# A change to a kernel

A Trainium2 kernel in raw Bass. Each change is traced through the code before it is run; then its result is given, and at the end why.

## The inputs

From the reference program:

~~~python
D_MODEL = 2048
BATCH = 1
SEQ = 256
DEPTH = 1
DEC_BATCH = 8
DEC_SEQ = 4
PAST_LEN = 1024
PAGE_SIZE = 128
HEAD_DIM = 64
MIX_A = D_MODEL // 2
H_A = MIX_A // HEAD_DIM
DIL_GROUPS = ((128, 1), (512, 4), (2048, 16))
WIN_MAX = 2048
N_BUCKETS = 32
MAX_DISTANCE = 2048
MIX_B = D_MODEL - MIX_A
H_B = 4
DV_B = MIX_B // H_B
DK_B = DV_B // 2
KEY_B = H_B * DK_B
GATE_RANK = 16
GATE_TAU = 16.0
GLA_CHUNK = 16
D_FF = ((8 * D_MODEL // 3 + 255) // 256) * 256
CONV_W = 3
EPS = 1e-6
ATTN_SCALE = HEAD_DIM ** -0.5
SPLIT_SIZES = (MIX_A, MIX_A, MIX_A, KEY_B, KEY_B, MIX_B, MIX_B, GATE_RANK)
IN_COLS = sum(SPLIT_SIZES)
kernel_name = 'hybrid_dilated_gla_convffn_step'
_drawn_inputs = setup_inputs
def setup_inputs(seed: int = 0) -> dict:
    key = jax.random.key(seed)
    ks = jax.random.split(key, 25)
    nrm = lambda i, shape, scale: scale * jax.random.normal(ks[i], shape, jnp.float32)
    gain = lambda i, shape: 1.0 + nrm(i, shape, 0.05)
    wbuf = min(WIN_MAX, PAST_LEN)
    return {
        'x_prompt': nrm(0, (BATCH, SEQ, D_MODEL), 1.0),
        'x_sample': nrm(1, (DEC_BATCH, DEC_SEQ, D_MODEL), 1.0),
        'cache_k_win': nrm(2, (DEPTH, DEC_BATCH, wbuf, H_A, HEAD_DIM), 1.0),
        'cache_v_win': nrm(3, (DEPTH, DEC_BATCH, wbuf, H_A, HEAD_DIM), 1.0),
        'state_gla': nrm(4, (DEPTH, DEC_BATCH, H_B, DK_B, DV_B), 1.0),
        'state_conv': nrm(5, (DEPTH, DEC_BATCH, CONV_W - 1, D_FF), 1.0),
        'c_prompt': nrm(6, (BATCH, D_MODEL), 1.0),
        'c_sample': nrm(7, (DEC_BATCH, D_MODEL), 1.0),
        'rel_bias': nrm(8, (N_BUCKETS, H_A), 0.5),
        'norm1_g': gain(9, (DEPTH, D_MODEL)),
        'norm2_g': gain(10, (DEPTH, D_MODEL)),
        'w_ada': nrm(11, (DEPTH, D_MODEL, 6 * D_MODEL), 0.5 * D_MODEL ** -0.5),
        'b_ada': nrm(12, (DEPTH, 6 * D_MODEL), 0.02),
        'w_in': nrm(13, (DEPTH, D_MODEL, IN_COLS), D_MODEL ** -0.5),
        'q_norm_g': gain(14, (DEPTH, HEAD_DIM)),
        'k_norm_g': gain(15, (DEPTH, HEAD_DIM)),
        'w_gate2': nrm(16, (DEPTH, GATE_RANK, KEY_B), GATE_RANK ** -0.5),
        'b_gate2': nrm(17, (DEPTH, KEY_B), 0.1),
        'a_out_g': gain(18, (DEPTH, HEAD_DIM)),
        'gla_out_g': gain(19, (DEPTH, DV_B)),
        'w_out': nrm(20, (DEPTH, D_MODEL, D_MODEL), D_MODEL ** -0.5),
        'w_up': nrm(21, (DEPTH, D_MODEL, 2 * D_FF), D_MODEL ** -0.5),
        'conv_w': nrm(22, (DEPTH, CONV_W, D_FF), CONV_W ** -0.5),
        'conv_b': nrm(23, (DEPTH, D_FF), 0.02),
        'w_down': nrm(24, (DEPTH, D_FF, D_MODEL), D_FF ** -0.5),
    }
def setup_inputs(seed=0):
    import zlib
    import numpy as np
    out = dict(_drawn_inputs(seed))
    spreads = {}
    factors = {'q_norm_g': 5.875, 'a_out_g': 5.344, 'gla_out_g': 8.0, 'conv_b': 27.297}
    for name, (base, spread) in spreads.items():
        noise = np.random.default_rng([zlib.crc32(name.encode()), seed]).standard_normal(out[name].shape)
        drawn = base * np.exp(spread * noise) if base else spread * noise
        out[name] = __import__('jax').numpy.asarray(drawn.astype(out[name].dtype))
    for name, factor in factors.items():
        out[name] = (out[name] * factor).astype(out[name].dtype)
    return out
~~~

## The kernel

This version passes the check below. Parts that the changes do not touch are left out, as marked.

~~~python
import math
from contextlib import ExitStack
import concourse.bass as bass
import numpy as np
from concourse import mybir
F32 = mybir.dt.float32
F32R = mybir.dt.float32r
ACT = mybir.ActivationFunctionType
ALU = mybir.AluOpType
AX_X = mybir.AxisListType.X
P = 128
D = 2048
SEQ = 256
NB, TS = 8, 4
NS = NB * TS
TOK = SEQ + NS
ROW = 320
# ... lines 18 to 36 left out
BUFS, CHUNK = 4, 1024
# ... lines 38 to 41 left out
CK = FAR + PAST // 2
KT = CK // P
# ... lines 44 to 58 left out
def constants():
    parts = []
# ... lines 61 to 94 left out
    rows = np.concatenate([prompt.reshape(-1, D), sample.reshape(-1, D)], 0)
    return np.ascontiguousarray(rows.reshape(-1, KD, P).transpose(2, 1, 0))
def vector_columns(v):
    rows = [v[n].reshape(-1, P) for n in ("norm1_g", "norm2_g", "b_ada")]
# ... lines 99 to 122 left out
    last = k[:, :, 4].transpose(0, 3, 6, 5, 1, 4, 2)
    return np.ascontiguousarray(np.concatenate([last.reshape(NB // 2, 2, P, 1024), near.reshape(NB // 2, 8, P, 1024)], 1))
def value_units(cache):
    v = cache[0][:, POSITIONS].reshape(NB // 2, 2, KT, P, 1024).transpose(0, 2, 1, 3, 4)
    return np.ascontiguousarray(v.reshape(NB // 2, 2 * KT, P, 1024))
# ... lines 128 to 135 left out
        self.sem, self.names, self.at = sem, names, 0
    def step(self, name):
        assert self.names[self.at] == name, (self.names[self.at], name)
        self.at = (self.at + 1) % len(self.names)
        return self.sem, 1
    def upto(self, name, turn=0):
        return self.sem, (turn + 1) * len(self.names) + self.names.index(name) + 1
def build(nc, a, o, bias_rows):
    ctx = ExitStack()
    with ctx:
        def sb(name, shape):
            return ctx.enter_context(nc.sbuf_tensor(name, shape, F32))
        def sem(name):
            return ctx.enter_context(nc.semaphore(name))
        def sbr(name, shape, within=ctx):
            return within.enter_context(nc.sbuf_tensor(name, shape, F32R))
        with ExitStack() as parts:
            parts.enter_context(nc.sbuf_tensor("before_v_parts", [P, 2560], F32))
            v_parts = sbr("v_parts", [P, DV], parts)[:, :]
        ring = sb("ring", [P, SLOTS, SLOT])
        xT = sb("xT", [P, KD, TOK])
        with ExitStack() as parts:
# ... lines 158 to 164 stand in the diff
        c32 = sb("c32", [P, KD, 32])
        modT = sb("modT", [P, 6 * KD, NC9])
        with ExitStack() as parts:
            kd_parts = sbr("kd_parts", [P, P], parts)[:, :]
        with ExitStack() as parts:
            new_rows = parts.enter_context(nc.sbuf_tensor("new_rows", [P, 2048], F32))[:, :]
            new_rows = new_rows.rearrange("p (h c) -> p h c", h=2)[0:NS, :, 0:512]
        gates = sb("gates", [P, 1024])
        kv_rows = gates[:, 0:512].rearrange("p (a c) -> p a c", a=4)
# ... lines 174 to 180 stand in the diff
            hlo = sbr("hlo", [P, KD, ROW], parts)[:, :, 0:TOK]
            whi = sbr("whi", [P, BUFS, CHUNK], parts)
            wlo = sbr("wlo", [P, BUFS, CHUNK], parts)
        rows_hi_lo = sb("rows_hi_lo", [P, 2 * KD * ROW])
        weights_hi_lo = sb("weights_hi_lo", [P, 2 * BUFS * CHUNK])
        ps = ctx.enter_context(nc.psum_tensor("ps", [P, 8, 512], F32))
        def cview(name, rows=P):
# ... lines 188 to 190 left out
        causal, causal_s, own_batch = cview("causal"), cview("causal_s", NS), cview("own_batch")
        sum_groups = cview("sum_groups")
        projf = proj[:, :, :].rearrange("p n c -> p (n c)")
        open_rows = [projf[:, c:c + 2048].rearrange("p (k c) -> p k c", k=4) for c in (4608, 6656)]
        cond = projf[:, 8704:8704 + KD * NC9].rearrange("p (k c) -> p k c", k=KD)
        c0, cn = CONST_LAYOUT["hot_p"][0], CONST_LAYOUT["mult_s"]
        temp = projf[:, 4608:4608 + cn[0] + cn[1] - c0]
# ... lines 198 to 200 left out
        relb = projf[:, 11300:11316]
        rel_rows = projf[:, 11328:11456]
        sq1 = [projf[:, t:t + 2 * TOK].rearrange("p (n c) -> p n c", n=2) for t in (8864, 9440, 10016, 10592, 11520, 12096)]
        sq1[4:4] = [work[:, t:t + 2 * TOK].rearrange("p (n c) -> p n c", n=2) for t in (0, 944)]
        sq2 = [work[:, t:t + 2 * TOK].rearrange("p (n c) -> p n c", n=2) for t in (0, 944)]
        lead_rows = [ring[:, :, 2048:2560], projf[:, 40 * TOK:40 * TOK + 2048].rearrange("p (k c) -> p k c", k=4)]
# ... lines 207 to 215 stand in the diff
        pr0 = 24 * TOK
        sqqk, prob = scratch(44 * TOK, 2, TOK), scratch(pr0, 2, 384)
        rsqk, probT = scratch(46 * TOK, 2, TOK), scratch(pr0 + 768, 2, 384)
        qkst = scratch(pr0 + 1536, 2, TOK)
        q_back = qkst[:, 0, :]
# ... lines 221 to 229 stand in the diff
            return s0[:, b // 2, b % 2, :]
        zb, ex, rso = work[:, 0:288], work[:, 288:576], work[:, 576:864]
        keep_g = work[:, 864:1152]
        qe, ke = work[:, 1152:1184], work[:, 1184:1216]
        attS = work[0:NS, 1216:1248]
        cumz = projf[:, 1152:1441]
        qp = projf[:, 1442:1698]
        ki = [projf[:, t:t + 256] for t in (1698, 1954, 6304, 6560)]
        att_rows = projf[:, 1698:2082]
        rb = projf[:, 2210:2219]
        dec = projf[:, 2220:2228]
        vbr = projf[:, 3456:4224].rearrange("p (t c) -> p t c", t=3)
        attT = projf[:, 4224:4608]
        kd = projf[:, 5760:6048]
        stp = projf[:, 6048:6304]
# ... lines 245 to 249 left out
        sqo = projf[:, 12544:13120].rearrange("p (j c) -> p j c", j=2)
        kdr = projf[:, 13120:13504].rearrange("p (t c) -> p t c", t=3)
        glrT = projf[:, 13504:13792]
        wg2 = qkS
        actT = projf[:, 0:KF * TOK].rearrange("p (n c) -> p n c", n=KF)
        tail = projf[:, KF * TOK:48 * TOK]
        gate_rows = projf[:, KD * TOK:KD * TOK + 4 * D].rearrange("p (l c) -> p l c", l=4)
        GW = 2 + SEQ + NB * 6
        gpad = work[:, 0:4 * GW].rearrange("p (n c) -> p n c", n=4)
# ... lines 259 to 267 stand in the diff
        gate_in = [sem(f"gate_slab_in{s}") for s in range(4)]
        lead_in = [sem(f"lead_slab_in{s}") for s in range(2)]
        first_in = [sem(f"first_slab_in{s}") for s in range(4)]
        fill_c, fill_warm = sem("condition_zeroed"), sem("warm_rows_filled")
        open_in = [sem(f"opening_slab_in{s}") for s in range(2)]
# ... lines 273 to 277 left out
        used = sem("chunks_used")
# ... lines 279 to 283 left out
        con_in, c_in, vec_in, rel_in, temp_in, gates_in, vrow_in = (
            sem(n) for n in ("con_in", "c_in", "vec_in", "rel_in", "temp_in", "gates_in", "vrow_in"))
# ... lines 286 to 288 left out
        k_out, v_out = sem("new_keys_out"), sem("v_rows_out")
# ... lines 290 to 295 left out
        PT_ = st("prep_tensor", "bias_p", "bias_s")
        PV_ = st("prep_vector", "zero_rel", "rel_rows", "bias_p", "bias_s0", "bias_s")
# ... lines 298 to 317 left out
        TT = st("pair_tensor", "v_rows", "scores", "probT", "out")
# ... lines 319 to 324 left out
        SO = st("sample_output_tensor", "probT", *(f"t{t}" for t in range(KT)), "v", "oT")
# ... lines 326 to 331 left out
        BV = st("late_ada_vector", "mod0", "mod1")
# ... lines 333 to 338 left out
        RG = st("gla_gated", "o")
# ... lines 340 to 350 left out
        FZ = st("first_fills", "keep", "zero_qd", "zero")
# ... lines 352 to 354 left out
        CH_IN, CH_OUT, CH_UP, CH_DOWN = 0, 96, 128, 304
# ... lines 356 to 426 left out
        LATE_AT = [24 + r // 2 * 4 for r in range(32)]
# ... lines 428 to 459 left out
        def late(name, G):
            return f"{name}{G % 2}", G // 2
        def head_pair(i, j):
            return 4 * (j // 2) + 2 * (i % 2) + j % 2
        def up_chunk(i, j):
# ... lines 465 to 475 stand in the diff
            return bass.AP(v.tensor, v.offset, [list(v.ap[0]), [apart, 2], [1, 512]])
        def unit_landed(x):
            return unit_in[x % HOMES], 16 * (x // HOMES + 1)
        def key_place(g, n):
            return 20 * g + (n + 2) % 10
# ... lines 481 to 484 left out
        block = ctx.enter_context(nc.Block())
        @block.sync
        def _(sp):
# ... lines 488 to 517 left out
            def out_half(w):
                n, c = out_chunk(2 * w)
                sp.wait_ge(lo_done, CH_OUT + 2 * w - 2)
                half_load(w_out, c // 2, n, out_slab(w)[0])
            def last_load(z):
                src = w_ada[:, z % KD, D * LATE_CHUNKS[2 + z // KD]:D * LATE_CHUNKS[2 + z // KD] + D]
                spare, at, _ = last_home(z)
                if z >= 4 and z not in (KD + 2, KD + 5):
                    sp.wait_ge(raw_used, RAW_OUT + z - (5 if z in (KD + 3, KD + 4) else 4) + 1)
                if spare:
                    sp.dma_start(gate_rows[:, at, :], src).then_inc(gate_in[at], 16)
                else:
                    sp.dma_start(ring[:, at, 0:D], src).then_inc(full[at], 16)
# ... lines 531 to 559 left out
            ada_load(10)
            sp.wait_ge(*NT[0].upto("s7"))
            ada_load(11)
            lead_load(4)
            lead_load(5)
            def unit_used(x):
# ... lines 566 to 585 stand in the diff
                src = a["cache_k_win"][g, k] if k < 10 else a["cache_v_win"][g, k - 10]
                sp.dma_start(unit_home(x), src.rearrange("p (h c) -> p h c", h=2)).then_inc(unit_in[x % HOMES], 16)
            def cache_loads(lo, hi):
                for x in range(lo, hi):
                    cache_load(x)
            asks = [(2 * w - 5.3, in_load, w) for w in range(4, 48)]
# ... lines 592 to 621 stand in the diff
            for _, ask, which in sorted(ends, key=lambda ask: ask[0]):
                ask(which)
            half = D_FF // 256
            columns = [0, half, 1, half + 1]
            for s in (0, 2):
                sp.wait_ge(lo_done, CH_UP - 2 + s)
# ... lines 628 to 631 left out
            for z in range(22, 26):
                last_load(z)
# ... lines 634 to 636 left out
            last_load(26)
            last_load(27)
# ... lines 639 to 642 left out
            last_load(28)
            last_load(29)
            half_loads(w_up, columns, CH_UP + 16, range(1, 3))
            last_load(30)
            last_load(31)
# ... lines 648 to 662 left out
        def _(pool):
# ... lines 664 to 673 left out
            pool.dma_start(gates[:, :], a["gates"]).then_inc(gates_in, 16)
# ... lines 675 to 689 left out
            with pool.Fori(0, PAIRS // 2) as i:
                for j in range(2):
# ... lines 692 to 700 left out
                    pool.dma_start(o["new_k"][bass.ds(p, 1)].rearrange("a p c -> p (a c)"), qkst[:, 1]).then_inc(k_out, 16)
                    pool.wait_ge(*TV.upto("vrows", p))
                    pool.sem_inc(pool_turns, 1)
                    cols = bass.ds(p * P, P)
                    vo = o["new_v_p"].rearrange("(t s) c -> s t c", s=P)
                    pool.dma_start(vo[:, :, cols], vrows).then_inc(v_out, 16)
                    pool.dma_start(o["new_v_s"][:, cols], vrows_s).then_inc(v_out, 16)
            pool.wait_ge(v_out, 256)
            pool.wait_ge(*TT.upto("out", PAIRS - 1))
            pool.wait_ge(*BT.upto(*late("turn", 1)))
            pool.dma_start(new_rows, o["new_v_s"].rearrange("t (h c) -> t h c", h=2)).then_inc(vrow_in, 16)
            pool.wait_ge(*OL.upto("l3"))
            pool.dma_start(history.rearrange("p n b r -> p (n b r)"), a["state_conv"].rearrange("p n c -> p (n c)")
                           ).then_inc(hist_in, 16)
            pool.wait_ge(*FV.upto("last", 10))
            pool.dma_start(o["new_conv"], last_taps).then_inc(conv_out, 16)
            for i in range(4):
                for h in range(2 if i < 3 else 1):
                    pool.wait_ge(*DV_.upto(f"u{h}", i))
# ... lines 720 to 722 left out
        def _(pe):
            mm, turn = nc.tensor.matmul, nc.tensor.transpose
            for s_ in (PT_, *NT, AT, BT, GT, TS_, TT, SB, SO, RT, OT):
                pe.sem_inc(s_.sem, len(s_.names))
            pe.sem_inc(used, BUFS)
            def biases():
                pe.wait_ge(temp_in, 32)
                pe.wait_ge(rel_in, 64)
                mm(ps[0:H_A, 6, :], relb[0:NBUCK, :], tview("hot_p", NBUCK), start=True,
                   stop=True).then_inc(*PT_.step("bias_p"))
                pe.wait_ge(*PV_.upto("rel_rows"))
                pe.wait_ge(*AF.upto("mod", 0))
                mm(ps[:, 5, :], rel_rows, tview("hot_s", P)[:, 0:512], start=True, stop=True)
                pe.wait_ge(*AA.upto("rows_a", 0))
                mm(ps[:, 3, 0:160], rel_rows, tview("hot_s", P)[:, 512:672], start=True,
                   stop=True).then_inc(*PT_.step("bias_s"))
            def idle_products(bank, n, rows=con):
                for _ in range(n):
                    mm(ps[:, bank, 0:256], rows[:, 0:P], rows[:, 0:256], start=True, stop=True)
            def norm_sum(norm, n):
                pe.wait_ge(*(NQ[norm].upto("a6") if n == 6 else NA[norm].upto("q7")))
                squares = sq2[n % 2] if norm else sq1[0 if n == 6 else 7]
                for k in range(2):
                    last = mm(ps[:, 4, 0:TOK], ones, squares[:, k, :], start=(n + k == 6), stop=(n + k == 8))
# ... lines 747 to 762 left out
            def early_slab(s):
                i, half = s // 8, s // 4 % 2
                if s == 8:
                    pe.wait_ge(*PV_.upto("bias_s"))
# ... lines 767 to 772 left out
            def early_turn(i, half):
                pe.wait_ge(*AA.upto("rows_b" if half else "rows_a", i))
                if half == 0:
                    pe.wait_ge(*AV.upto("mod", i - 1))
# ... lines 777 to 797 left out
            def late_ada(r):
                G = r // KD
# ... lines 800 to 802 left out
                if r % KD == 0:
                    pe.wait_ge(*BS.upto(*late("rows", G - 1)))
                    pe.wait_ge(*BV.upto(*late("mod", G - 1)))
# ... lines 806 to 811 left out
            def late_turn(G):
                pe.wait_ge(*BS.upto(*late("rows", G)))
                pe.wait_ge(*BV.upto(*late("mod", G - 1)))
# ... lines 815 to 819 left out
            def first_units():
                for j in range(8):
# ... lines 822 to 830 left out
                    last.then_inc(used, 1)
# ... lines 832 to 834 left out
            def unit(bank, u, chunks, between):
                for c in range(4):
# ... lines 837 to 843 left out
                    last.then_inc(used, 1)
                    between(c)
            def half_chunk(j):
# ... lines 847 to 861 left out
                last.then_inc(used, 1)
# ... lines 863 to 871 left out
            def in_chunk(j):
# ... lines 873 to 888 left out
                elif c == 0:
                    for t in range(2):
                        if n == 22 and t:
                            pe.wait_ge(*BV.upto(*late("mod", 1)))
# ... lines 893 to 902 left out
                last.then_inc(used, 1)
            def gate_rank():
                pe.wait_ge(gates_in, 16)
                pe.wait_ge(*AV.upto("mod", 3))
# ... lines 907 to 926 left out
            def head(h, r):
                if r == 0:
# ... lines 929 to 931 left out
                    mm(ps[:, 7, 0:TOK], wg2[:, P * h:P * h + P], glrT, start=True, stop=True).then_inc(*RT.step("z"))
# ... lines 933 to 944 left out
                if r == 4:
                    pe.wait_ge(*RV.upto("ki0", h))
                    mm(ps[0:NS, 7, 384:384 + NS], ke, qe_own, start=True, stop=True).then_inc(*RT.step("att_s"))
# ... lines 948 to 953 left out
                    turn(ps[0:NS, 4, SEQ:SEQ + P], kd[:, SEQ:TOK], ident).then_inc(*RT.step("kdrows"))
                if r == 5:
# ... lines 956 to 960 left out
                    mm(ps[:, 4, 0:DV], kdr[:, 1, :], vbr[:, 1, :], start=False, stop=True).then_inc(*RT.step("state"))
# ... lines 962 to 992 left out
            def pair(p, r):
# ... lines 994 to 999 left out
                if r == 2:
# ... lines 1001 to 1007 left out
                    last.then_inc(*TT.step("v_rows"))
# ... lines 1009 to 1014 left out
                    last.then_inc(*TT.step("scores"))
                if r == 4:
# ... lines 1017 to 1020 left out
                    last.then_inc(*TT.step("probT"))
                if r == 5:
# ... lines 1023 to 1030 left out
                    last.then_inc(*TT.step("out"))
            def out_product(m):
# ... lines 1033 to 1035 left out
                pe.wait_ge(lo_done, CH_OUT + m + 1)
                if m == 0:
                    pe.wait_ge(*OL.upto("l0"))
                    pe.wait_ge(tile_v, kept(22))
                    pe.wait_ge(*BV.upto(*late("mod", 1)))
# ... lines 1041 to 1056 left out
                last.then_inc(used, 1)
# ... lines 1058 to 1082 left out
            def query(g, i, j):
                return qd[g % 2][:, 32 * (4 * i + j):32 * (4 * i + j) + 32]
            def scores(g, n):
                if n == 8:
                    pe.wait_ge(*SQ.upto("qd", g))
# ... lines 1088 to 1092 left out
                if n < 8:
                    for i in range(4):
                        last = mm(ps[32 * i:32 * i + 32, 4, 256 * (n // 4):256 * (n // 4) + 256], query(g, i, n % 4),
                                  keys[:, i // 2, 256 * (i % 2):256 * (i % 2) + 256], start=(n % 4 == 0), stop=(n % 4 == 3))
                else:
                    for j in (2 * (n - 8), 2 * (n - 8) + 1):
                        for i in range(4):
                            last = mm(ps[32 * i:32 * i + 32, 5, 0:P], query(g, i, j), keys[:, j % 2, P * i:P * i + P],
                                      start=(j == 0), stop=(j == 3))
                last.then_inc(*SB.step(f"s{n}"))
            def new_scores(g):
                for j in range(4):
                    for i in range(4):
                        mm(ps[32 * i:32 * i + 32, 5, P:P + NS], query(g, i, j), kS[:, head_pair(i, j), :],
                           start=(j == 0), stop=(j == 3))
            def probabilities(g):
                pe.wait_ge(*SV.upto("norm", g))
                pe.wait_ge(*SU.upto("out", g - 1))
                for t in range(KT):
                    turn(ps[:, 6 + t // 4, P * (t % 4):P * (t % 4) + P], sc[:, P * t:P * t + P], ident)
                turn(ps[0:NS, 7, P:2 * P], sc[:, CK:CK + NS], ident).then_inc(*SO.step("probT"))
            def values(g):
                pe.wait_ge(*SA.upto("probT", g))
                pe.wait_ge(vrow_in, 16)
                for t in range(KT):
                    for b in range(2):
                        pe.wait_ge(*unit_landed(value_place(g, t, b)))
                    for i in range(4):
                        rows, at = slice(32 * i, 32 * i + 32), 256 * (i % 2)
                        v_rows = unit_home(value_place(g, t, i // 2))[:, :, at:at + 256]
                        last = mm(ps[rows, 7, :], sT[:, t, rows], v_rows, start=(t == 0), stop=False)
                    last.then_inc(*SO.step(f"t{t}"))
                for i in range(4):
                    rows, at = slice(32 * i, 32 * i + 32), 256 * (i % 2)
                    last = mm(ps[rows, 7, :], sT[0:NS, KT, rows], new_rows[:, :, at:at + 256], start=False, stop=True)
                last.then_inc(*SO.step("v"))
            def output(g):
                pe.wait_ge(*SA.upto("orow", g))
                for j in range(4):
                    last = turn(ps[:, 6, P * j:P * j + P], orow[:, P * j:P * j + P], ident)
                last.then_inc(*SO.step("oT"))
            def head_sums(n):
                pe.wait_ge(*OA.upto(f"sq{n}"))
                if n:
                    pe.wait_ge(*OV.upto("ms0"))
                for k in range(4):
                    last = mm(ps[:, 4 + k, 0:TOK], halves, proj[:, 8 + 4 * n + k, :], start=True, stop=True)
# ... lines 1140 to 1203 left out
            for i in range(4):
                for kg in range(4):
                    for h in range(2):
# ... lines 1207 to 1210 left out
                        for kc in range(3):
# ... lines 1212 to 1225 left out
                            last.then_inc(used, 1)
        @block.scalar
        def _(act):
# ... lines 1229 to 1266 left out
            def hi(i, j, slabs, chunks, turn=16, n=CHUNK, loads=None):
# ... lines 1268 to 1270 left out
                act.wait_ge(used, i * turn + (chunks + j + 1))
                f(whi[:, j % BUFS, 0:n], ring[:, s % SLOTS, n * (at % 2):n * (at % 2) + n],
                  ACT.Copy).then_inc(hi_done, 1)
            def in_hi(j):
# ... lines 1275 to 1279 left out
                act.wait_ge(used, CH_IN + j + 1)
                if j < HALVED:
                    f(whi[:, j % BUFS, :], ring[:, slot, CHUNK * (j % 2):CHUNK * (j % 2) + CHUNK], ACT.Copy).then_inc(hi_done, 1)
# ... lines 1283 to 1286 left out
            def late_rows(G):
                act.wait_ge(raw_used, RAW_ADA2 + KD * G + KD)
                act.wait_ge(*BT.upto(*late("turn", G - 1)))
                if G == 0:
                    act.wait_ge(*AT.upto("turn_b", 3))
                f(mrow[:, :], ps[:, (3, 3, 5, 6)[G], :], ACT.Copy).then_inc(*BS.step(f"rows{G % 2}"))
            def spent(i, chunks, j):
                act.wait_ge(used, i * 16 + (chunks + BUFS + j))
            def ada_rows(i, half):
                act.wait_ge(raw_used, 8 * i + 4 * half + 4)
                act.wait_ge(*AT.upto("turn_a" if half else "turn_b", i - 1 + half))
                f(mrow[:, :], ps[:, 7 if half else 3, :], ACT.Copy).then_inc(*AA.step("rows_b" if half else "rows_a"))
# ... lines 1299 to 1304 left out
            def half_copy(j, r):
                act.wait_ge(tile_done, 3 * j + r + 1)
                if j >= 2:
                    act.wait_ge(*PV_.upto("bias_s"))
# ... lines 1309 to 1325 left out
            def early_copy(j):
                act.wait_ge(used, CH_IN + BUFS + j + 1)
                act.wait_ge(tile_a, j)
                f(proj[:, UNITS[CHUNKS[j][0]], :], ps[:, early_banks(j)[0], 0:TOK], ACT.Copy).then_inc(tile_a, 1)
            def tile_copy(n):
                act.wait_ge(used, CH_IN + BUFS + 4 * n + 4)
# ... lines 1332 to 1342 left out
            def last_silus():
                act.wait_ge(used, CH_IN + BUFS + CH_OUT)
# ... lines 1345 to 1353 left out
            def head(h, r):
# ... lines 1355 to 1361 left out
                if r == 3:
# ... lines 1363 to 1374 left out
                    f(vbr[0:NS, 2, :], ps[0:NS, 6, 0:256], ACT.Copy).then_inc(*RA.step("vrows"))
# ... lines 1376 to 1395 left out
            def pair(p, r):
# ... lines 1397 to 1409 left out
                if r == 5:
                    act.wait_ge(*TT.upto("probT", p))
                    act.wait_ge(*TT.upto("out", p - 1))
                    f(probT, ps[:, 6:8, 0:384], ACT.Copy).then_inc(*TA.step("probT"))
            def gated_hi(k):
                act.wait_ge(*RG.upto("o", k))
                if k == 0:
                    act.wait_ge(used, CH_IN + BUFS + CH_OUT - 1)
                f(hhi[:, 8 + 2 * k:10 + 2 * k, :], proj[:, 40 + 2 * k:42 + 2 * k, :], ACT.Copy).then_inc(*OG.step(f"h{k}"))
            def out_hi(m):
                slot, landed = out_slab(m // 2)
                act.wait_ge(full[slot], landed)
                act.wait_ge(used, CH_OUT + m + (3 if 2 <= m < 14 else 1))
# ... lines 1423 to 1425 left out
            for j in range(HALVED - 3, LAST):
# ... lines 1427 to 1444 left out
                if j - 1 in LATE_AT[KD - 1::KD]:
                    late_rows(LATE_AT.index(j - 1) // KD)
# ... lines 1447 to 1456 left out
                for p in range(PAIRS):
                    pair(p, j - pair_at(p))
                    if gates_now and j == pair_at(p) + 5 and j < CH_OUT:
# ... lines 1460 to 1465 left out
            def softmax(g):
                act.wait_ge(*SV.upto("max", g))
                f(sc, sc, ACT.Exp, bias=stat[:, 0:1], accum_out=stat[:, 1:2]).then_inc(*SA.step("exp"))
            def probabilities(g):
                act.wait_ge(*SO.upto("probT", g))
                act.wait_ge(*SO.upto("v", g - 1))
                f(sT[:, 0:4, :].rearrange("p t c -> p (t c)"), ps[:, 6, :], ACT.Copy)
                f(sT[:, 4, :], ps[:, 7, 0:P], ACT.Copy)
                f(sT[0:NS, 5, :], ps[0:NS, 7, P:2 * P], ACT.Copy).then_inc(*SA.step("probT"))
# ... lines 1475 to 1480 stand in the diff
            out_hi(1)
            for g in range(NB // 2):
                softmax(g)
                out_hi(3 * g + 2)
                probabilities(g)
# ... lines 1486 to 1530 left out
            def act_parts(c, wait):
                act.wait_ge(used, wait)
# ... lines 1533 to 1567 left out
            def down_hi(i, j):
# ... lines 1569 to 1573 left out
                act.wait_ge(used, i * 24 + (CH_DOWN + j + 1))
# ... lines 1575 to 1590 left out
        def _(dve):
# ... lines 1592 to 1594 left out
            v.memset(mrow[:, :], 1.0).then_inc(fill_warm, 1)
# ... lines 1596 to 1608 left out
            def biases():
                dve.wait_ge(*PT_.upto("bias_p"))
                v.tensor_tensor(btab, ps[0:H_A, 6, :], tview("mult_p", H_A), ALU.add).then_inc(*PV_.step("bias_p"))
                dve.wait_ge(*PT_.upto("bias_s"))
                ms = tview("mult_s", P)
                v.tensor_tensor(bias_s[:, 0:512], ps[:, 5, :], ms[:, 0:512], ALU.add)
                v.tensor_tensor(bias_s[:, 512:CK], ps[:, 3, 0:P], ms[:, 512:CK], ALU.add).then_inc(*PV_.step("bias_s0"))
                new = ps[:, 3, P:P + NS].rearrange("p (a c) -> p a c", a=1).to_broadcast([P, 4, NS])
                v.tensor_tensor(bias_s[:, CK:].rearrange("p (g c) -> p g c", g=4), new,
                                ms[:, CK:].rearrange("p (g c) -> p g c", g=4), ALU.add).then_inc(*PV_.step("bias_s"))
            def lo(i, j, chunks, turn=16, n=CHUNK):
# ... lines 1620 to 1622 left out
                v.tensor_tensor(wlo[:, j % BUFS, 0:n], ring[:, s % SLOTS, n * (at % 2):n * (at % 2) + n],
                                whi[:, j % BUFS, 0:n].bitcast(F32), ALU.subtract).then_inc(lo_done, 1)
            def out_lo(m):
                slot = out_slab(m // 2)[0]
                dve.wait_ge(hi_done, CH_OUT + m + 1)
# ... lines 1628 to 1634 left out
            def late_mod(G):
# ... lines 1636 to 1638 left out
                dve.wait_ge(*BT.upto(*late("turn", G)))
                v.tensor_tensor(modT[:, t:t + KD, :], src, bias.to_broadcast([P, KD, NC9]),
                                ALU.add).then_inc(*BV.step(f"mod{G % 2}"))
            def spent(i, chunks, j):
                dve.wait_ge(used, i * 16 + (chunks + BUFS + j))
            def mod(i):
# ... lines 1645 to 1648 left out
                last.then_inc(*AV.step("mod"))
# ... lines 1650 to 1704 left out
            def norm_group(j):
                dve.wait_ge(*AV.upto("mod", j))
# ... lines 1707 to 1735 left out
            def half_mod(z):
# ... lines 1737 to 1741 left out
                last.then_inc(*(AV if z else AF).step("mod"))
            def half_norm(z):
                k0 = 2 * z
                scaled, moved = (NF, NF) if z else (NS_[0], NG[0])
                dve.wait_ge(*(AV if z else AF).upto("mod", 0))
# ... lines 1747 to 1759 left out
            def in_lo(j):
                slot = in_slab(j // 2)[0]
                if j < HALVED:
                    dve.wait_ge(hi_done, CH_IN + j + 1)
                    v.tensor_tensor(wlo[:, j % BUFS, :], ring[:, slot, CHUNK * (j % 2):CHUNK * (j % 2) + CHUNK],
                                    whi[:, j % BUFS, :].bitcast(F32), ALU.subtract).then_inc(lo_done, 1)
# ... lines 1766 to 1782 left out
            def half_copy(j, r):
                if r < 3:
                    dve.wait_ge(tile_done, 3 * j + r + 1)
                else:
                    dve.wait_ge(used, CH_IN + BUFS + j + 1)
# ... lines 1788 to 1812 left out
            def early_copy(j):
                dve.wait_ge(used, CH_IN + BUFS + j + 1)
# ... lines 1815 to 1824 left out
            def tile_copy(n):
                dve.wait_ge(used, CH_IN + BUFS + 4 * n + 4)
# ... lines 1827 to 1830 left out
            def keep_ones():
# ... lines 1832 to 1836 left out
                v.memset(kept[:, :, 0:1], 0.0).then_inc(*FZ.step("keep"))
            def head(h, r):
# ... lines 1839 to 1851 left out
                if r == 2:
# ... lines 1853 to 1855 left out
                    dve.wait_ge(*FZ.upto("keep"))
# ... lines 1857 to 1900 left out
                if r == 6:
                    dve.wait_ge(*RT.upto("att_turned", h))
                    v.tensor_tensor(attT, ps[:, 7, 0:384], causal, ALU.mult).then_inc(*RV.step("att"))
                    v.tensor_tensor(attS, ps[0:NS, 7, 384:384 + NS], causal_s, ALU.mult).then_inc(*RV.step("att_s"))
# ... lines 1905 to 1931 left out
            def gate(n):
# ... lines 1933 to 1935 left out
                v.tensor_tensor(out, out, proj[:, 32 + 2 * h:34 + 2 * h, :], ALU.mult).then_inc(*RG.step("o"))
            pg = proj[:, :, :].rearrange("p (g n) c -> p g n c", n=8)
            def pair(p, r):
# ... lines 1939 to 1947 left out
                if r == 2:
                    dve.wait_ge(*TA.upto("rs", p))
                    if p:
                        dve.wait_ge(k_out, 16 * p)
# ... lines 1952 to 1960 left out
                if r == 3:
                    dve.wait_ge(*TT.upto("scores", p))
# ... lines 1963 to 1977 left out
                    dve.wait_ge(*TT.upto("v_rows", p))
                    if p:
                        dve.wait_ge(v_out, 32 * p)
                    v.tensor_copy(vrows, ps[:, 7, 0:256].rearrange("p (t c) -> p t c", t=2))
                    v.tensor_copy(vrows_s, ps[0:NS, 7, 256:384]).then_inc(*TV.step("vrows"))
                    dve.wait_ge(*TA.upto("exp", p))
                    v.reciprocal(stat[:, 8:12], stat[:, 4:8]).then_inc(*TV.step("recip"))
# ... lines 1985 to 1991 left out
                if r == 6:
                    dve.wait_ge(*TT.upto("out", p))
                    v.tensor_copy(proj[:, p, 0:SEQ], ps[:, 4, 0:SEQ]).then_inc(*TO.step("out"))
            def queries(g):
# ... lines 1996 to 2002 left out
                last.then_inc(*SQ.step("qd"))
            for j in range(HALVED - 3, LAST + 1):
# ... lines 2005 to 2014 left out
                if j - 2 in ADA_AT[7::8]:
                    i = 1 + ADA_AT[7::8].index(j - 2)
                    dve.wait_ge(*AT.upto("turn_b", i))
                    mod(i)
# ... lines 2019 to 2026 left out
                if HALVED < j < CH_OUT - 3:
# ... lines 2028 to 2032 left out
                if j - 2 in LATE_AT[KD - 1::KD]:
                    late_mod(LATE_AT.index(j - 2) // KD)
# ... lines 2035 to 2041 left out
                    if j != pair_at(p):
                        pair(p, j - pair_at(p))
                if j == LAST - 2:
                    out_lo(0)
                    gated_lo(0)
# ... lines 2047 to 2053 stand in the diff
                dve.wait_ge(*SB.upto("s7", g))
                dve.wait_ge(*SO.upto("probT", g - 1))
                sd = HD ** -0.5
                for out, src, bias in ((sc[:, 0:512], ps[:, 4, :], bias_s[:, 0:512]),
                                       (sc[:, 512:CK], ps[:, 5, 0:P], bias_s[:, 512:CK]),
                                       (sc[:, CK:CK + NS], ps[:, 5, P:P + NS], bias_s[:, g * NS + CK:g * NS + CK + NS])):
# ... lines 2060 to 2062 left out
                v.tensor_reduce(out=stat[:, 0:1], in_=sc, axis=AX_X, op=ALU.max,
                                negate=True).then_inc(*SV.step("max"))
            def norm_scores(g):
                dve.wait_ge(*SA.upto("exp", g))
                v.reciprocal(stat[:, 2:3], stat[:, 1:2]).then_inc(*SV.step("recip"))
                dve.wait_ge(*SV.upto("recip", g))
                v.tensor_scalar(sc, sc, stat[:, 2:3], None, ALU.mult).then_inc(*SV.step("norm"))
            def output(g):
                dve.wait_ge(*SO.upto("oT", g))
# ... lines 2072 to 2078 left out
            def gated(gate, tile, psum, out, steps, n, i):
                c = psum.shape[1]
                tmp = (out_tmp if steps is UV else tmp_s)[:, 64 * (n % 2):64 * (n % 2) + NS * c]
# ... lines 2082 to 2097 left out
            def out_tiles(e):
                dve.wait_ge(used, CH_OUT + BUFS + 2 * e + 2)
# ... lines 2100 to 2183 left out
            v.memset(gpad[:, :, 0:2], 0.0).then_inc(*FZ.step("zero"))
            dve.wait_ge(*FZ.upto("zero"))
# ... lines 2186 to 2245 left out
            def down_turn(i, end):
                def out(h):
                    dve.wait_ge(used, i * 24 + (CH_DOWN + BUFS + 21 + 3 * h))
# ... lines 2249 to 2253 left out
                def last_out():
# ... lines 2255 to 2258 left out
                    dve.wait_ge(used, 3 * 24 + (CH_DOWN + BUFS + 24))
                    dve.wait_ge(*DV_.upto("u1", 3))
                    gated(5 * KD, 15, ps[:, 3:4, :], lambda m: yst[:, 3, :], DE, 0, 0)
                for j in range(LEAD, end):
# ... lines 2263 to 2270 left out
                    v.tensor_tensor(wlo[:, jj % BUFS, 0:n], ring[:, (2 * kg + h) % SLOTS, CHUNK * kc:CHUNK * kc + n],
                                    whi[:, jj % BUFS, 0:n].bitcast(F32), ALU.subtract).then_inc(lo_done, 1)
# ... lines 2273 to 2293 left out
def kernel(**inputs):
# ... lines 2295 to 2297 left out
    tables, gates = constants(), gate_tables(inputs["w_in"], inputs["w_gate2"])
# ... lines 2299 to 2322 left out
~~~

## The check

Each version is built for the chip and then run in the instruction-level simulator with its race detector on. The run must end, and the outputs must be finite and agree with the reference within bounds. A version can fail by a data race, a semaphore race, a deadlock, NaN or inf, wrong values, a read of memory that it has not written, or a refusal by the build. The simulator fills memory that was never written with NaN and refuses most reads of bytes that still belong to an earlier tile.

## Change 1, to the kernel above

~~~diff
--- before.py
+++ after.py
@@ -158,7 +158,7 @@
             parts.enter_context(nc.sbuf_tensor("before_kdm", [P, 40 * TOK], F32))
             kdm = sbr("kdm", [P, NB * P], parts)[:, :]
         proj = sb("proj", [P, 48, TOK])
-        work = sb("work", [P, 2048])
+        work = sb("work", [P, 2048 + 256])
         keep = CONST_LAYOUT["sum_groups"][0] + NC9
         con = sb("con", [P, keep])
         small = sb("small", [P, 313])
@@ -174,7 +174,8 @@
         qkS = gates[:, 512:1024]
         qS = qkS[:, 0:256].rearrange("p (n c) -> p n c", n=PAIRS)
         kS = qkS[:, 256:512].rearrange("p (n c) -> p n c", n=PAIRS)
-        mrow = sb("mrow", [P, 512])
+        wide_rows = sb("wide_rows", [P, 1024])
+        mrow = wide_rows[:, 0:512]
         sb("line_end", [P, 8])
         with ExitStack() as parts:
             hhi = sbr("hhi", [P, KD, ROW], parts)[:, :, 0:TOK]
@@ -207,9 +208,9 @@
         hraw = projf[:, 0:KD * TOK].rearrange("p (n c) -> p n c", n=KD)
         btab = work[0:H_A, 0:512]
         rs = work[:, 656:944]
-        bias_s = work[:, 1248:2016]
+        bias_s = work[:, 1280:2048]
         wglr = kv_rows[:, :, :].rearrange("p a (k c) -> p (a k) c", c=32)
-        stat = work[:, 2016:2032]
+        stat = work[:, 2048:2064]
         def scratch(lo, g, n):
             v = projf[:, lo:lo + g * n]
             return v.rearrange("p (g c) -> p g c", g=g)
@@ -221,9 +222,9 @@
         vrows, vrows_s = kv_rows[:, 2:4, :], work[0:NS, 1024:1152]
         bias_p = work[:, 0:1024].rearrange("p (j e c) -> p j e c", j=2, e=2)
         kv0 = 8 * TOK
-        qd = [projf[:, kv0 + 1024 + 512 * n:kv0 + 1536 + 512 * n] for n in range(2)]
-        sc = projf[:, kv0 + 2048:kv0 + 2720]
-        orow = projf[:, kv0 + 2720:kv0 + 3232]
+        qd = [projf[:, c:c + 512] for c in (3840, 6144)]
+        sc = projf[:, 10752:11424]
+        orow = work[:, 768:1280]
         sT = work[:, 0:768].rearrange("p (t c) -> p t c", t=6)
         s0 = ring[:, :, 2048:2560].rearrange("p s (e v) -> p s e v", e=2)
         def old_state(b):
@@ -259,9 +260,9 @@
         cv = work[:, 1224:1832].rearrange("p (n c) -> p n c", n=2)
         last_taps = gates[:, 0:KF * 18].rearrange("p (n c) -> p n c", n=KF)
         history = tail[:, 128:128 + KF * 16].rearrange("p (n b r) -> p n b r", n=KF, b=NB)
-        tmp_s, out_tmp = work[:, 1904:2032], work[:, 768:896]
+        tmp_s, out_tmp = work[:, 1904:2032], work[:, 2080:2208]
         yst = work[:, 0:1152].rearrange("p (n c) -> p n c", n=4)
-        HOMES = 22
+        HOMES = 23
         full = [sem(f"slot_full{s}") for s in range(SLOTS)]
         unit_in = [sem(f"cache_unit_in{h}") for h in range(HOMES)]
         raw_used = sem("raw_slabs_used")
@@ -465,11 +466,11 @@
             return j % 2 * 4 + j // 2 if i == 0 and j < 8 else j
         ringf = ring[:, :, :].rearrange("p s c -> p (s c)")
         UNIT_AT = [(ringf, c, 512) for c in (2048, 3072, 4096, 7680, 8704, 9728)]
-        UNIT_AT += [(ringf, 5120, 5632), (projf, 2304, 512), (projf, 5600, 512)]
+        UNIT_AT += [(ringf, 5120, 5632), (projf, 2304, 512), (projf, 4608, 512), (projf, 3328, 2304), (wide_rows, 0, 512)]
         UNIT_AT += [(rows_hi_lo, 0, 512), (rows_hi_lo, 5120, 512), (rows_hi_lo, 1024, 512), (rows_hi_lo, 6144, 512),
-                    (rows_hi_lo, 2048, 5120)]
+                    (rows_hi_lo, 2048, 5120), (projf, 9152, 512)]
         UNIT_AT += [(weights_hi_lo, c, 512) for c in (2048, 6144, 3072, 7168)]
-        UNIT_AT += [(projf, c, 512) for c in (6656, 7680, 9152, 10176)]
+        UNIT_AT += [(projf, c, 512) for c in (6656, 7680)]
         def unit_home(x):
             store, c, apart = UNIT_AT[x % HOMES]
             v = store[:, c:c + 512]
@@ -566,20 +567,21 @@
                 g, k = x // 20, x % 20
                 return SB.upto(f"s{(k - 2) % 10}", g) if k < 10 else SO.upto(f"t{(k - 10) // 2}", g)
             def cache_load(x):
-                if x < 8:
+                if x < 7:
                     sp.wait_ge(s0_out, 128)
                     sp.wait_ge(raw_used, RAW_OUT - 1 if x < 3 else RAW_OUT)
-                    if x == 7:
-                        sp.wait_ge(*TT.upto("v_rows", 3))
-                elif x == 8:
-                    sp.wait_ge(*TT.upto("v_rows", 6))
-                elif x < 18:
-                    sp.wait_ge(used, CH_OUT + BUFS - (3 if x < 11 else 2 if x < 14 else 1 if x < 16 else 0))
-                elif x < 20:
+                elif x < 10:
+                    sp.wait_ge(*TT.upto("v_rows", 5 if x == 9 else 3))
+                elif x == 10:
+                    sp.wait_ge(*BV.upto(*late("mod", 1)))
+                elif x < 16:
+                    sp.wait_ge(used, CH_OUT + BUFS - (3 if x < 13 else 2))
+                elif x == 16:
+                    sp.wait_ge(*RG.upto("o", 1))
+                elif x < 21:
+                    sp.wait_ge(used, CH_OUT + BUFS - (1 if x < 19 else 0))
+                elif x < HOMES:
                     sp.wait_ge(*TT.upto("out", PAIRS - 1))
-                elif x < 22:
-                    sp.wait_ge(k_out, 128)
-                    sp.wait_ge(*RG.upto("o", x - 18))
                 else:
                     sp.wait_ge(*unit_used(x - HOMES))
                 g, k = x // 20, x % 20
@@ -592,30 +594,30 @@
             asks += [(ADA_AT[a_ - 6] + 0.5, lead_load, a_) for a_ in (6, 7)]
             asks += [(ADA_AT[a_ - 4] + 1.2, lead_load, a_) for a_ in range(8, 24)]
             asks += [(LATE_AT[r - 2] + 1.4 if r >= 2 else ADA_AT[20 + r] + 1.2, late_load, r) for r in range(32)]
-            asks += [(LATE_AT[31] + 1.4, cache_load, x) for x in range(8)]
+            asks += [(LATE_AT[31] + 1.4, cache_load, x) for x in range(11)]
             for _, ask, which in sorted(asks, key=lambda ask: ask[0]):
                 ask(which)
-            cache_load(8)
             out_half(0)
             out_half(1)
-            cache_loads(9, 32)
+            cache_loads(11, 33)
             out_half(2)
             out_half(3)
-            cache_loads(32, 52)
+            cache_loads(33, 53)
             out_half(4)
             out_half(5)
-            cache_loads(52, 72)
+            cache_loads(53, 73)
             out_half(6)
-            cache_loads(72, 80)
+            cache_loads(73, 80)
             out_half(7)
             sp.wait_ge(*SB.upto("s7", 3))
-            last_load(0)
             last_load(2)
             last_load(3)
             out_half(8)
             sp.wait_ge(*SO.upto("t0", 3))
+            last_load(0)
+            out_half(9)
+            sp.wait_ge(*SO.upto("t2", 3))
             last_load(1)
-            out_half(9)
             ends = [(2 * w - 5.0, out_half, w) for w in range(10, 16)]
             ends += [(last_place(z - 4) + 1.2, last_load, z) for z in range(4, KD + 2)]
             ends += [(22.0, last_load, KD + 2), (23.0, last_load, KD + 5), (28.2, last_load, KD + 3), (28.3, last_load, KD + 4)]
@@ -1475,6 +1477,8 @@
             def output(g):
                 act.wait_ge(*SO.upto("v", g))
                 act.wait_ge(*SO.upto("oT", g - 1))
+                if g == 0:
+                    act.wait_ge(v_out, 256)
                 f(orow, ps[:, 7, :], ACT.Copy).then_inc(*SA.step("orow"))
             gated_hi(2)
             gated_hi(3)
@@ -2047,7 +2051,8 @@
                     gated_lo(1)
                     dve.wait_ge(*PV_.upto("bias_s"))
                     dve.wait_ge(*TT.upto("v_rows", PAIRS - 1))
-                    v.memset(projf[:, kv0 + 1024:kv0 + 2048], 0.0).then_inc(*FZ.step("zero_qd"))
+                    v.memset(qd[0], 0.0)
+                    v.memset(qd[1], 0.0).then_inc(*FZ.step("zero_qd"))
                     dve.wait_ge(*FZ.upto("zero_qd"))
                     queries(0)
             def maxima(g):
~~~

### Trace

**Step 1. The hunks in order.**
- Storage: `work` grows from 2048 to 2304 columns. `mrow` becomes the first half of a new 1024-column `wide_rows`.
- Views in `work`: `bias_s` moves to 1280:2048, `stat` to 2048:2064, `orow` to 768:1280, `out_tmp` to 2080:2208.
- Views in `projf`: `qd` is at 3840 and 6144, `sc` at 10752:11424.
- `HOMES` goes from 22 to 23. `UNIT_AT` gains a home in `wide_rows` and moves and reorders the `projf` homes.
- `cache_load` gets a new chain of waits. The `k_out` wait goes, and `BV mod1` and `RG o` waits appear.
- SP order: eleven cache loads sit in `asks`, the batches shift by one, and `last_load(0)` and `last_load(1)` come later.
- ACT `output(0)` waits for `v_out` 256. The DVE memset of `qd` is split in two.

**Step 2. `work`.** KD is 16, TOK is 288, and CK is 640 (768 minus 4·32). `bias_s` is 768 wide and ends at 2048, `stat` ends at 2064, and `out_tmp` is 2080..2208; all lie inside 2304. `orow` 768..1280 lies beside `sT` 0..768 and ends where `bias_s` starts. It covers `vrows_s` at 1024..1152, which Pool sends out with `v_out`. Is that read finished before ACT writes `orow`? The added `act.wait_ge(v_out, 256)` covers 8 pairs × 2 DMAs × 16 = 256. For g > 0 no further `v_out` DMA exists. Closed.

**Step 3. `projf` homes.** Home 7 is 2304..3328 and home 8 is 4608..5632. Home 9 is 3328..3840 with 5632..6144. Home 16 is 9152..10176, home 21 is 6656..7680, and home 22 is 7680..8704. `qd` takes 3840..4352 and 6144..6656, and `sc` takes 10752..11424. No two of them overlap.

Value tiles start at tile 16, column 4608. Home 8 reaches tile 19 (5472..5760), the tile of pair 3, and waits for `v_rows` 3. Home 9 reaches tile 21 (6048..6336), the tile of pair 5, and waits for `v_rows` 5. These waits match the tiles. `qd[1]` reaches tile 23, and the memset follows `v_rows` of PAIRS-1.

**Step 4. Home 16 and `sc`.** Home 16 touches gate tiles 32 to 35, which `gate(20)` and `gate(21)` read; `RG.upto("o", 1)` fits. `sc` lies on tiles 37 to 39, which `gate(22)` and `gate(23)` read on DVE. The place of those gates relative to `maxima(0)` is in omitted lines, so this stays open.

**Step 5. `last_load` delays.** With 23 homes, group 3 values 70..79 take homes 1..10. Units 70 and 71 are homes 1 and 2, freed at `t0`. Units 72, 73 and 74 are homes 3, 4 and 5, freed by `t2`. If loads 0 and 1 go to ring slots 1 and 3, the new waits on `t0` and `t2` fit. `last_home` is left out.

**Step 6. SP order.** `cache_load(9)` and `cache_load(10)` now stand at ask 84 + 1.4 = 85.4, ahead of `in_load(46)` at 86.7. Can `BV mod1` be met by then? DVE runs `late_mod(1)` at j = 86, before chunk 92 is needed. Whether `v_rows` 5 also comes before chunk 92 depends on `pair_at`, which is not printed.

**Step 7. The dropped `k_out` wait.** `qkst[:, 1]` is 8736..9024, and home 16 begins at 9152, so no home touches it. `gate_rows[2]` is 8704..10752 and does. Whether a load goes there this early is hidden; left as a doubt.

**Step 8. Home 10, `(wide_rows, 0, 512)`.** It covers `wide_rows` columns 0..512 and 512..1024 on all 128 partitions. Who else owns these bytes? `mrow` is one owner, and its late groups 0 and 1 are over at `BV mod1`.

`new_rows` must be placed too. It is allocated as `[P, 2048]` F32 inside a `with ExitStack() as parts:` that closes at once. `gates = sb("gates", [P, 1024])` is allocated next, so it starts at the same address. After `gates` comes `wide_rows`, as `mrow` did before. In 4-byte columns from that base, `gates` is 0..1024 and `wide_rows` is 1024..2048.

The view is `rearrange("p (h c) -> p h c", h=2)[0:NS, :, 0:512]`. Half h=0 is columns 0..512, the `kv_rows` part of `gates`. Half h=1 is columns 1024..1536, which is `wide_rows[0:32, 0:512]`. Pool's `pool.wait_ge(*BT.upto(*late("turn", 1)))` before the `new_rows` DMA agrees: it protects the old `mrow`, which sat at these bytes.

**Step 9. Is there an order between the two writers?** SP writes unit 10 after `sp.wait_ge(*BV.upto(*late("mod", 1)))`. Pool writes `new_rows` after `v_out` 256, `TT out` of the last pair and `BT` turn 1, and signals `vrow_in`. In the printed code SP's `cache_load(10)` does not wait for `vrow_in`, and Pool does not wait for `unit_in[10]`. Both are DMA writes to partitions 0..31, columns 0..512 of `wide_rows`. They come from two issuing engines, and the Trainium skill's DMA page says that nothing but a completion semaphore orders such transfers.

**Step 10. Could a schedule save it?** PE `values(0)` waits for `vrow_in` and for unit 10, `value_place(0, 0, 0)`, before its first product. So both writes have landed before either is read. It then reads unit 10 through `unit_home` at t = 0 and `new_rows[:, :, at:at + 256]` at the end, from the same bytes. One of the two is lost whichever lands last.

Later trips repeat it. Units 33, 56 and 79 use home 10 again (33 = 10 + 23) and overwrite `new_rows` columns that every later `values(g)` still reads. `new_rows` is loaded only once. Unit 33 waits for `unit_used(10)`, the end of `t0` of group 0 (`SO t0`), yet the same `values(0)` reads `new_rows` after `t4`. That is an unordered pair: a DMA write against a PE read.

**Step 11. Remaining places.** `mrow` is written again for G = 2 only after the last ada rows. `last_load(1)` waits for `SO t2` of group 3, and `values(3)` is one unbroken run on PE, so unit 79 is read before those products. That access is ordered. The storage growth is 256 + 512 columns, 3 KiB per partition; the total cannot be formed here.

**Step 12. Weighing.** The collision between home 10 and the second half of `new_rows` follows from the printed allocations and holds on every schedule. The race detector should report two unordered DMA writes there, or the reload against PE's read. Wrong values would also follow, but at the comparison, which comes later. The doubts about `pair_at`, `k_out` and the gates are weaker, since they hang on unseen lines. The forecast is a data race.

Verdict before the run: it fails with a data race (chance of passing: 4 in 100).

### Result

The version read memory that it had not written, or went out of bounds.

~~~text
RuntimeError: Attempt to read data for sbuf tensor wide_rows (id: 21) accessed memory that's potentially conflicting with
  - new_rows (line 170, 
~~~

## Trying a fix

Steps 8 to 10 found it: the message's `wide_rows` read is home 10, and `new_rows` (line 170) owns `wide_rows[0:32, 0:512]`; the message is cut there. Home 10 needs 1024 columns beyond those 512. Printed free gaps are too small or likely fall to `gate_rows`, hence a wider tensor.

~~~diff
--- before.py
+++ after.py
@@ -175,5 +175,5 @@
         qS = qkS[:, 0:256].rearrange("p (n c) -> p n c", n=PAIRS)
         kS = qkS[:, 256:512].rearrange("p (n c) -> p n c", n=PAIRS)
-        wide_rows = sb("wide_rows", [P, 1024])
+        wide_rows = sb("wide_rows", [P, 1536])
         mrow = wide_rows[:, 0:512]
         sb("line_end", [P, 8])
@@ -467,5 +467,5 @@
         ringf = ring[:, :, :].rearrange("p s c -> p (s c)")
         UNIT_AT = [(ringf, c, 512) for c in (2048, 3072, 4096, 7680, 8704, 9728)]
-        UNIT_AT += [(ringf, 5120, 5632), (projf, 2304, 512), (projf, 4608, 512), (projf, 3328, 2304), (wide_rows, 0, 512)]
+        UNIT_AT += [(ringf, 5120, 5632), (projf, 2304, 512), (projf, 4608, 512), (projf, 3328, 2304), (wide_rows, 512, 512)]
         UNIT_AT += [(rows_hi_lo, 0, 512), (rows_hi_lo, 5120, 512), (rows_hi_lo, 1024, 512), (rows_hi_lo, 6144, 512),
                     (rows_hi_lo, 2048, 5120), (projf, 9152, 512)]
~~~

Home 10 now covers `wide_rows` columns 512 to 1536, while `mrow` and the second half of `new_rows` keep 0 to 512, so units 10, 33, 56 and 79 leave those rows alone. The patch costs 2 KiB more per partition, and the total depends on the left-out size of `con`. The failed run had reached the first value products, so an earlier deadlock is unlikely. Later orders of `sc`, the gates and `last_load` remain unproved. Chance of passing: 71 in 100.

The patched version was refused by the build.

~~~text
AssertionError: ran out of SBUF while allocating tensor wlo (dt.float32r[128, 4, 1024]); need 16384B, have 15328B (base=214016, top=229344)
  line 2317, in kernel: build(nc, a, o, bias_rows)
  line 184, in build: wlo = sbr("wlo", [P, BUFS, CHUNK], parts)
  line 151, in sbr: return within.enter_context(nc.sbuf_tensor(name, shape, F32R))
~~~

### A second try, on top of the first

The first try had the fault right, but its patch fell short on space: `wlo` needs 16384 B and has 15328 B, so 1056 B or 264 columns are missing, and 512 were added. The rows must leave `wide_rows` for at most 248 added columns. The last product of `values` reads 256 columns at the same place in each half, so the even columns fit side by side in `gates[:, 0:512]`. The odd ones need two places at one stride. `projf` 4352:4608 lies between `qd[0]` and home 8, and `work` has 96 columns unused after `out_tmp`. Growing it by 160 to 2464 gives the second place, 2208:2464, and `proj` and `work` are neighbours, so one aliased tensor reaches both at stride 13824 + 2208 - 4352 = 11680. Home 10 and `wide_rows` return to change 1.

~~~diff
--- before.py
+++ after.py
@@ -158,6 +158,9 @@
             parts.enter_context(nc.sbuf_tensor("before_kdm", [P, 40 * TOK], F32))
             kdm = sbr("kdm", [P, NB * P], parts)[:, :]
+        with ExitStack() as parts:
+            odd_rows = parts.enter_context(nc.sbuf_tensor("odd_rows", [P, 48 * TOK + 2464], F32))[0:NS, 4352:4608]
+            odd_rows = bass.AP(odd_rows.tensor, odd_rows.offset, [list(odd_rows.ap[0]), [48 * TOK + 2208 - 4352, 2], [1, 256]])
         proj = sb("proj", [P, 48, TOK])
-        work = sb("work", [P, 2048 + 256])
+        work = sb("work", [P, 2464])
         keep = CONST_LAYOUT["sum_groups"][0] + NC9
         con = sb("con", [P, keep])
@@ -167,13 +170,11 @@
         with ExitStack() as parts:
             kd_parts = sbr("kd_parts", [P, P], parts)[:, :]
-        with ExitStack() as parts:
-            new_rows = parts.enter_context(nc.sbuf_tensor("new_rows", [P, 2048], F32))[:, :]
-            new_rows = new_rows.rearrange("p (h c) -> p h c", h=2)[0:NS, :, 0:512]
         gates = sb("gates", [P, 1024])
+        new_rows = [gates[0:NS, 0:512].rearrange("p (h c) -> p h c", h=2), odd_rows]
         kv_rows = gates[:, 0:512].rearrange("p (a c) -> p a c", a=4)
         qkS = gates[:, 512:1024]
         qS = qkS[:, 0:256].rearrange("p (n c) -> p n c", n=PAIRS)
         kS = qkS[:, 256:512].rearrange("p (n c) -> p n c", n=PAIRS)
-        wide_rows = sb("wide_rows", [P, 1536])
+        wide_rows = sb("wide_rows", [P, 1024])
         mrow = wide_rows[:, 0:512]
         sb("line_end", [P, 8])
@@ -467,5 +468,5 @@
         ringf = ring[:, :, :].rearrange("p s c -> p (s c)")
         UNIT_AT = [(ringf, c, 512) for c in (2048, 3072, 4096, 7680, 8704, 9728)]
-        UNIT_AT += [(ringf, 5120, 5632), (projf, 2304, 512), (projf, 4608, 512), (projf, 3328, 2304), (wide_rows, 512, 512)]
+        UNIT_AT += [(ringf, 5120, 5632), (projf, 2304, 512), (projf, 4608, 512), (projf, 3328, 2304), (wide_rows, 0, 512)]
         UNIT_AT += [(rows_hi_lo, 0, 512), (rows_hi_lo, 5120, 512), (rows_hi_lo, 1024, 512), (rows_hi_lo, 6144, 512),
                     (rows_hi_lo, 2048, 5120), (projf, 9152, 512)]
@@ -711,5 +712,7 @@
             pool.wait_ge(*TT.upto("out", PAIRS - 1))
             pool.wait_ge(*BT.upto(*late("turn", 1)))
-            pool.dma_start(new_rows, o["new_v_s"].rearrange("t (h c) -> t h c", h=2)).then_inc(vrow_in, 16)
+            for e in range(2):
+                pool.dma_start(new_rows[e], o["new_v_s"].rearrange("t (h c) -> t h c", h=2)[:, :, 256 * e:256 * e + 256]
+                               ).then_inc(vrow_in, 16)
             pool.wait_ge(*OL.upto("l3"))
             pool.dma_start(history.rearrange("p n b r -> p (n b r)"), a["state_conv"].rearrange("p n c -> p (n c)")
@@ -1116,5 +1119,5 @@
             def values(g):
                 pe.wait_ge(*SA.upto("probT", g))
-                pe.wait_ge(vrow_in, 16)
+                pe.wait_ge(vrow_in, 32)
                 for t in range(KT):
                     for b in range(2):
@@ -1126,6 +1129,6 @@
                     last.then_inc(*SO.step(f"t{t}"))
                 for i in range(4):
-                    rows, at = slice(32 * i, 32 * i + 32), 256 * (i % 2)
-                    last = mm(ps[rows, 7, :], sT[0:NS, KT, rows], new_rows[:, :, at:at + 256], start=False, stop=True)
+                    rows = slice(32 * i, 32 * i + 32)
+                    last = mm(ps[rows, 7, :], sT[0:NS, KT, rows], new_rows[i % 2], start=False, stop=True)
                 last.then_inc(*SO.step("v"))
             def output(g):
~~~

Against the refused version 512 columns go and 160 come, which frees 352 where 264 were missing. Home 10 no longer meets the new rows, and PE waits for both loads. Tile 15 is free by `TT out` of the last pair, which Pool awaits, and the old `sc` lay there through the sample scores. New risks are the aliased tensor's stride and a left-out user of `new_rows` or tile 15; hidden `sc` or gate orders remain too. Chance of passing: 66 in 100.

The patched version passed the check.

The pass confirms that the collision on home 10 is gone; it was not run on a chip. The patch cures the fault and keeps all of change 1, for 160 more columns of `work` and a second load. Pool's `BT` wait no longer guards the new rows; no version without it was run. "The rows must leave `wide_rows`" is too strong: 256 columns could have stayed, had `work` given up its spare 96. The first try's `gate_rows` remark guessed at `last_home`.

## Why change 1 failed

The deciding rule is printed in the check: most reads of bytes that still belong to an earlier tile are refused. The refused read is likely PE's read of unit 10 in `values(0)`, which waits for both loads, and Pool's landed last.

In the passing kernel these bytes were `mrow`, and `BT.upto(*late("turn", 1))` kept Pool's load behind its reads. A chip would be harmed too, by the code: in the 512 shared columns of partitions 0..31, what lands first is lost, which is half 0 of the unit or half 1 of the new rows. Not run.

The trace in hindsight. Steps 8 to 10 found the bytes, both writers and both readers. Step 12 went wrong: "The race detector should report two unordered DMA writes there". It assumed that the two writes are unordered; the run got past both without a race report. The printed check says the simulator "refuses most reads of bytes that still belong to an earlier tile", and step 8 had just shown two tensor names over one address. Step 10 shows that PE reads them under both names, so whichever load lands last, one of the reads meets the other name's bytes. With no race between the two writes, that called for the refusal of a read, not a data race.

Step 10 is right that one content is lost "whichever lands last": it is the one that lands first, and of the unit only half 0, on partitions 0..31.

Step 11 holds where "those products" are those of late group 2: unit 79 is k = 19, hence `t4`, but `last_load(1)` waits for `t2` of group 3 and `values(3)` runs unbroken, so PE reaches them only after `t4`. Its open storage total turned out to matter: change 1 fitted, but 512 further columns did not. Step 1 is loose where it says that `RG` `o` waits appear: the old chain already had two, for units 20 and 21, and the new one has one, for unit 16. The doubts of steps 4 and 7 named no certain second fault. The patched version keeps `sc`, `RG` `o` 1 on home 16 and the dropped `k_out` wait, and it passed.

To carry over. When a change gives a new use to a tensor that shares its address with one from a closed allocation scope, list each name's reads of the shared bytes. If the last writer can have used another name, expect this simulator's ownership refusal where the writes are ordered.
